# A change to a kernel

A Trainium2 kernel in raw Bass. Each change is traced through the code before it is run; then its result is given, and at the end why.

## The inputs

From the reference program:

~~~python
D_MODEL = 1024
BATCH = 1
SEQ = 256
DEPTH = 2
CHUNK = 64
HEAD_DIM = 64
ATT_HEADS = 8
ATT_KV_HEADS = 2
ATT_GROUP = ATT_HEADS // ATT_KV_HEADS
WINDOW = 128
WIN_CHUNKS = WINDOW // CHUNK
RET_HEADS = 4
RET_QK_DIM = 64
RET_V_DIM = 128
D_ATT = ATT_HEADS * HEAD_DIM
D_KV = ATT_KV_HEADS * HEAD_DIM
D_RQK = RET_HEADS * RET_QK_DIM
D_RET = RET_HEADS * RET_V_DIM
D_MIX = D_ATT + D_RET
D_IN = D_ATT + 2 * D_KV + 2 * D_RQK + 2 * D_RET
SPLIT_POINTS = [D_ATT, D_ATT + D_KV, D_ATT + 2 * D_KV, D_ATT + 2 * D_KV + D_RQK,
                D_ATT + 2 * D_KV + 2 * D_RQK, D_ATT + 2 * D_KV + 2 * D_RQK + D_RET]
N_BUCKETS = 32
MAX_DISTANCE = 128
D_FF = 2816
N_EXPERTS = 8
TOP_K = 2
N_DENSE = (DEPTH + 1) // 2
N_MOE = DEPTH // 2
EPS = 1e-6
NEG = -1e30
kernel_name = "hybrid_swa_sink_retention_moe_block"
f32 = jnp.float32
_drawn_inputs = setup_inputs
def setup_inputs(seed: int = 0) -> dict:
    key = jax.random.key(seed)
    ks = jax.random.split(key, 16)
    nrm = lambda k, shape, scale: jax.random.normal(k, shape, f32) * scale
    return {
        "x": nrm(ks[0], (BATCH, SEQ, D_MODEL), 1.0),
        "ln_mix": 1.0 + nrm(ks[1], (DEPTH, D_MODEL), 0.02),
        "w_in": nrm(ks[2], (DEPTH, D_MODEL, D_IN), D_MODEL ** -0.5),
        "w_out": nrm(ks[3], (DEPTH, D_MIX, D_MODEL), D_MIX ** -0.5),
        "rel_bias_table": nrm(ks[4], (N_BUCKETS, ATT_HEADS), 0.5),
        "sinks": nrm(ks[5], (DEPTH, ATT_HEADS), 1.0),
        "ln_ffn": 1.0 + nrm(ks[6], (DEPTH, D_MODEL), 0.02),
        "ffn_w_gate": nrm(ks[7], (N_DENSE, D_MODEL, D_FF), D_MODEL ** -0.5),
        "ffn_w_up": nrm(ks[8], (N_DENSE, D_MODEL, D_FF), D_MODEL ** -0.5),
        "ffn_w_down": nrm(ks[9], (N_DENSE, D_FF, D_MODEL), D_FF ** -0.5),
        "router_w": nrm(ks[10], (N_MOE, D_MODEL, N_EXPERTS), D_MODEL ** -0.5),
        "exp_w_gate": nrm(ks[11], (N_MOE, N_EXPERTS, D_MODEL, D_FF), D_MODEL ** -0.5),
        "exp_w_up": nrm(ks[12], (N_MOE, N_EXPERTS, D_MODEL, D_FF), D_MODEL ** -0.5),
        "exp_w_down": nrm(ks[13], (N_MOE, N_EXPERTS, D_FF, D_MODEL), D_FF ** -0.5),
        "ln_final": 1.0 + nrm(ks[14], (D_MODEL,), 0.02),
    }
def setup_inputs(seed=0):
    import zlib
    import numpy as np
    out = dict(_drawn_inputs(seed))
    spreads = {}
    factors = {'sinks': 3.158, 'ln_final': 2.878}
    for name, (base, spread) in spreads.items():
        noise = np.random.default_rng([zlib.crc32(name.encode()), seed]).standard_normal(out[name].shape)
        drawn = base * np.exp(spread * noise) if base else spread * noise
        out[name] = __import__('jax').numpy.asarray(drawn.astype(out[name].dtype))
    for name, factor in factors.items():
        out[name] = (out[name] * factor).astype(out[name].dtype)
    return out
~~~

## The kernel

This version passes the check below. Parts that the changes do not touch are left out, as marked.

~~~python
from contextlib import ExitStack
import numpy as np
import concourse.bass as bass
from concourse import mybir
F32 = mybir.dt.float32
F32R = mybir.dt.float32r
I32 = mybir.dt.int32
ALU = mybir.AluOpType
ACT = mybir.ActivationFunctionType
AX = mybir.AxisListType.X
P = 128
SEQ, D_MODEL, DEPTH = 256, 1024, 2
TT = SEQ // P
DK = D_MODEL // P
CHUNK, HEAD_DIM = 64, 64
NCH = SEQ // CHUNK
ATT_HEADS, KV_HEADS = 8, 2
PAIRS = ATT_HEADS // 2
RET_HEADS, RET_V = 4, 128
D_ATT = ATT_HEADS * HEAD_DIM
D_IN = 2304
COL_K, COL_V = 512, 640
COL_RQ, COL_RV, COL_RG = 768, 1280, 1792
N_BUCKETS, MAX_DISTANCE = 32, 128
D_FF = 2816
N_EXPERTS = 8
EPS = 1e-6
NEG = -1e30
REL = 192
UNIT = 2048
PIECE = UNIT // 2
RING = 11
HIGHS, LOWS = 6, 3
IN_N = 256
IN_UNITS = D_IN // IN_N
OUT_UNITS = DK // 2
FC = 256
NJ = D_FF // FC
FT = D_FF // P
GU_UNITS = 2 * NJ
DOWN_UNITS = FT // 2
FFN_UNITS = GU_UNITS + DOWN_UNITS
FFN_PIECES = 2 * FFN_UNITS
GU_PIECES = 2 * GU_UNITS
MIX_UNITS = IN_UNITS + OUT_UNITS
MIX_PIECES = 2 * MIX_UNITS
FRONT_UNITS = 2 * MIX_UNITS + FFN_UNITS
FRONT_PIECES = 2 * FRONT_UNITS
IN_PIECES = 2 * IN_UNITS
PROB_TURN, RET_TURN, ATT_OUT, RET_OUT, YR_TURN = 12, 13, 14, 17, 20
RET_SCORE = {15: (0, 1), 16: (2, 3)}
SPREAD_BANKS = (4, 5, 2, 3)
C_ID, C_IOTA, C_TRI, C_ONE, C_DEC = 0, 128, 256, 384, 512
C_COS = C_DEC + RET_HEADS * 256
C_SIN = C_COS + TT * 64
C_RANK = C_SIN + TT * 64
C_FOLD = C_RANK + TT * N_EXPERTS
C_ALL = C_FOLD + N_EXPERTS
CHOSEN = 1000.0
def by_pool(p):
    return p % 4 == 3
def lows(p, first=0):
    if p < first:
        done = [-sum(by_pool(q) == b for q in range(p + 1, first)) for b in (False, True)]
    else:
        done = [sum(by_pool(q) == b for q in range(first, p + 1)) for b in (False, True)]
    return done
def constants():
# ... lines 69 to 74 left out
    c[0:2 * N_EXPERTS, C_FOLD:C_FOLD + N_EXPERTS] = np.tile(np.eye(N_EXPERTS), (2, 1))
# ... lines 76 to 82 left out
    sign = np.tile([-1.0, 1.0], 32)
# ... lines 84 to 89 left out
def bucket_rows():
    rel = np.arange(REL) - 127
    half = N_BUCKETS // 2
    exact = half // 2
    dist = np.abs(rel)
    ratio = np.log(np.maximum(dist, 1).astype(np.float32) / np.float32(exact)).astype(np.float32)
    large = exact + (ratio / np.float32(np.log(MAX_DISTANCE / exact)) * np.float32(half - exact)).astype(np.int32)
    bucket = np.where(rel > 0, half, 0) + np.where(dist < exact, dist, np.minimum(large, half - 1))
    return (np.arange(N_BUCKETS)[:, None] == bucket[None, :]).astype(np.float32)
class Chain:
    def __init__(self, eng, sem):
        self.eng, self.sem, self.n = eng, sem, 0
    def __call__(self, ins):
        self.n += 1
        ins.then_inc(self.sem, 1)
        self.eng.wait_ge(self.sem, self.n)
    def also(self, ins):
        self.n += 1
        ins.then_inc(self.sem, 1)
def trunk(nc, x, ln_mix, w_in, w_out, rel_bias_table, sinks, ln_ffn, ffn_w_gate, ffn_w_up, ffn_w_down,
          router_w, exp_w_gate, exp_w_up, exp_w_down, ln_final, consts, buckets, out):
    with ExitStack() as ctx:
        def sb(name, shape, dt=F32):
            return ctx.enter_context(nc.sbuf_tensor(name, shape, dt))
        def sem(name):
            return ctx.enter_context(nc.semaphore(name))
# ... lines 116 to 118 left out
        x_sb = sb("x_sb", [P, TT, D_MODEL])
        aT_hi = sb("aT_hi", [P, DK, SEQ], F32R)
        aT_lo = sb("aT_lo", [P, DK, SEQ], F32R)
# ... lines 122 to 124 left out
        rstd = sb("rstd", [P, 3, 2])
# ... lines 126 to 147 left out
        def at(name, offset, shape, dt=F32):
            return nc.alloc_sbuf_tensor_at(name, shape, dt, offset=base_of + offset)
        y = at("y", 0, [P, TT, D_MODEL])
        xg_hi = at("xg_hi", 0, [P, TT, D_MODEL], F32R)
        xg = at("xg", 18432, [P, TT, D_MODEL])
# ... lines 153 to 175 left out
        gain = at("gain", 43008, [P, D_MODEL])
# ... lines 177 to 182 left out
        pick = at("pick", 32768, [P, TT, P], F32R)
# ... lines 184 to 186 left out
        psum = ctx.enter_context(nc.psum_tensor("psum", [P, 8, 512], F32))
        def bank(b):
            return psum[:, b, :]
        def turned(n, k):
            b = ((0, 1, 4, 5) if n == 2 else (0, 1, 2, 3))[k // 2]
            return psum[:, b, (k % 2) * SEQ:(k % 2 + 1) * SEQ]
        def gain_of(n, k):
            col = ((n % 2) * DEPTH + n // 2) * DK + k
            return gain_col[:, col:col + 1]
        def proj_bank(layer, u, t):
            return 4 + (2 * u + t + 2 * layer) % 4
        def xg_lo(t, k):
            return (aT_hi, aT_lo)[t][:, k, P:2 * P]
# ... lines 200 to 203 left out
        skew = nc.dram_tensor("skew", [ATT_HEADS, 64, REL], F32, kind="Internal").ap()
# ... lines 205 to 211 left out
        gain_landed, rw_landed = sem("gain_landed"), sem("rw_landed")
# ... lines 213 to 215 left out
        xg_made, xg_hi_made, xg_lo_made, router_done, lgT_out = (
            sem("xg_made"), sem("xg_hi_made"), sem("xg_lo_made"), sem("router_done"), sem("lgT_out"))
        squared, var_made, root_made = sem("squared"), sem("var_made"), sem("root_made")
        rstd_made = sem("rstd_made")
        h_turned, h_hi, h_lo = sem("h_turned"), sem("h_hi"), sem("h_lo")
# ... lines 221 to 230 left out
        x_added = sem("x_added")
# ... lines 232 to 237 left out
        picked, gathered, g_hi, g_lo = sem("picked"), sem("gathered"), sem("g_hi"), sem("g_lo")
        pick_turned, put_ready = sem("pick_turned"), sem("put_ready")
        put_cleared = sem("put_cleared")
        oe_hi_made, oe_lo_made, spread = sem("oe_hi_made"), sem("oe_lo_made"), sem("spread")
        banks_cleared, rstd_e_made = sem("banks_cleared"), sem("rstd_e_made")
        out_made, out_written = sem("out_made"), sem("out_written")
        vec_links, pool_links = sem("vec_links"), sem("pool_links")
        front = []
        for layer in range(DEPTH):
# ... lines 247 to 251 left out
        def landed_by(kind):
            return 32 if kind == "gu" else 16
# ... lines 254 to 264 left out
        def wait_lows(eng, p, lead=(0, 0), first=0):
            b = by_pool(p)
            eng.wait_ge((lo_vec, lo_pool)[b], lead[b] + lows(p, first)[b])
        assert FRONT_PIECES % 4 == FFN_PIECES % 4 and FFN_UNITS % RING == 0
        assert FFN_PIECES % HIGHS == 0 and FFN_PIECES % LOWS == 0
        def high_slot(p):
            return w_hi[:, (p - FRONT_PIECES) % HIGHS, :]
        def low_slot(p):
            return w_lo[:, (p - FRONT_PIECES) % LOWS, :]
        def raw_piece(slot, half):
            return raw[:, slot, half * PIECE:(half + 1) * PIECE]
        def high_part(act, p):
            if p >= FRONT_PIECES:
                return
            if p % 2 == 0:
                act.wait_ge(raw_landed[(p // 2) % RING], front_landed[p // 2])
            if p >= HIGHS:
                act.wait_ge(piece_used, p - HIGHS + 1)
            nc.scalar.activation(high_slot(p), raw_piece((p // 2) % RING, p % 2), ACT.Copy).then_inc(hi_made, 1)
        def low_part(eng, p, pool):
            if p >= FRONT_PIECES or by_pool(p) != pool:
                return
            eng.wait_ge(hi_made, p + 1)
            if p >= LOWS:
                eng.wait_ge(piece_used, p - LOWS + 1)
            eng.tensor_tensor(low_slot(p), raw_piece((p // 2) % RING, p % 2),
                              high_slot(p).bitcast(F32), ALU.subtract).then_inc((lo_vec, lo_pool)[pool], 1)
        def high_part_e(act, i, q):
            if q >= FFN_PIECES:
                return
            slot = e_slot[q // 2]
            if q % 2 == 0:
                act.wait_ge(raw_landed[slot], e_total[slot] * i + (front_total[slot] + e_landed[q // 2]))
            act.wait_ge(piece_used, FFN_PIECES * i + (FRONT_PIECES + q - HIGHS + 1))
            nc.scalar.activation(w_hi[:, q % HIGHS, :], raw_piece(slot, q % 2), ACT.Copy).then_inc(hi_made, 1)
        def low_part_e(eng, i, q, pool):
            if q >= FFN_PIECES or by_pool(q) != pool:
                return
            eng.wait_ge(hi_made, FFN_PIECES * i + (FRONT_PIECES + q + 1))
            eng.wait_ge(piece_used, FFN_PIECES * i + (FRONT_PIECES + q - LOWS + 1))
            eng.tensor_tensor(w_lo[:, q % LOWS, :], raw_piece(e_slot[q // 2], q % 2),
                              w_hi[:, q % HIGHS, :].bitcast(F32), ALU.subtract).then_inc((lo_vec, lo_pool)[pool], 1)
        block = ctx.enter_context(nc.Block())
        @block.sync
        def _(sp):
            def load(kind, slot, u, gate, up, down):
                if kind == "gu":
                    j, half = u // 2, u % 2
                    dst = raw[:, slot, :].rearrange("p (k g n) -> p k g n", k=4, g=2)
                    for g, w in enumerate((gate, up)):
                        src = w[half * 4 * P:(half + 1) * 4 * P, j * FC:(j + 1) * FC]
                        sp.dma_start(dst[:, :, g, :], src.rearrange("(k p) n -> p k n", p=P)).then_inc(raw_landed[slot], 16)
                else:
                    dst = raw[:, slot, :].rearrange("p (k n) -> p k n", k=2)
                    src = down[u * 2 * P:(u + 1) * 2 * P, :]
                    sp.dma_start(dst, src.rearrange("(k p) n -> p k n", p=P)).then_inc(raw_landed[slot], 16)
            def load_x(h):
                cols = slice(512 * h, 512 * (h + 1))
                sp.dma_start(x_sb[:, :, cols], x[0, :, cols].rearrange("(t p) d -> p t d", p=P)).then_inc(x_landed[h], 16)
# ... lines 324 to 350 left out
            def load_expert(i, e):
                for m in range(FFN_UNITS):
                    slot = e_slot[m]
                    freed = []
                    for half in range(2):
                        q = 2 * (m - RING) + half
                        b = by_pool(q % FFN_PIECES)
                        if q >= 0:
                            rel = lows(q)[b]
                        else:
                            rel = lows(FFN_PIECES + q, FFN_PIECES)[b]
                        freed.append(((lo_vec, lo_pool)[b], sp.to_reg(lows_e[b] * i + (lows_front[b] + rel))))
                    for s, value in freed:
                        sp.wait_ge(s, value)
                    if m < GU_UNITS:
                        j, hf = m // 2, m % 2
                        dst = raw[:, slot, :].rearrange("p (k g n) -> p k g n", k=4, g=2)
                        for g, w in enumerate((exp_w_gate, exp_w_up)):
                            src = w[0, bass.ds(e, 1), hf * 4 * P:(hf + 1) * 4 * P, j * FC:(j + 1) * FC]
                            sp.dma_start(dst[:, :, g, :], src.rearrange("e (k p) n -> p (e k) n", p=P)).then_inc(raw_landed[slot], 16)
                    else:
                        u = m - GU_UNITS
                        dst = raw[:, slot, :].rearrange("p (k n) -> p k n", k=2)
                        src = exp_w_down[0, bass.ds(e, 1), u * 2 * P:(u + 1) * 2 * P, :]
                        sp.dma_start(dst, src.rearrange("e (k p) n -> p (e k) n", p=P)).then_inc(raw_landed[slot], 16)
            with sp.Fori(0, N_EXPERTS) as i:
                load_expert(i, i)
            sp.wait_ge(route_ready, 1)
            n = sp.value_load(passes_i[0:1, 0:1], min_val=1, max_val=2)
            with sp.If(n > 1):
                with sp.Fori(N_EXPERTS, 2 * N_EXPERTS) as i:
                    load_expert(i, i - N_EXPERTS)
            with sp.Else():
                pass
            for t in range(TT):
                sp.wait_ge(out_made, t + 1)
                sp.dma_start(out[0, t * P:(t + 1) * P, :], y[:, t, :]).then_inc(out_written, 16)
            sp.wait_ge(out_written, 16 * TT)
        @block.gpsimd
        def _(pool):
            pool.dma_start(sink_all[:], sinks.rearrange("l h -> (l h)").partition_broadcast(P)).then_inc(sinks_landed, 16)
# ... lines 392 to 435 left out
            pool.wait_ge(gain_landed, 16)
            pool.wait_ge(x_added, 12)
            for t in range(TT):
                pool.tensor_tensor(xg[:, t, :], x_sb[:, t, :], gain[:], ALU.mult).then_inc(xg_made, 1)
            pool.wait_ge(router_done, 1)
            for t in range(TT):
                pool.wait_ge(xg_hi_made, t + 1)
                pool.tensor_tensor((aT_hi, aT_lo)[t][:, :, P:2 * P], xg[:, t, :].rearrange("p (k d) -> p k d", d=P),
                                   xg_hi[:, t, :].bitcast(F32).rearrange("p (k d) -> p k d", d=P), ALU.subtract).then_inc(xg_lo_made, 1)
            pool.wait_ge(xg_made, TT)
            pool.dma_start(gain[:], ln_final.partition_broadcast(P)).then_inc(gain_landed, 16)
            pool.wait_ge(route_ready, 1)
            n = pool.value_load(passes_i[0:1, 0:1], min_val=1, max_val=2)
            with pool.Fori(0, n * N_EXPERTS) as i:
                for q in range(FFN_PIECES):
                    low_part_e(pool, i, q, True)
        @block.scalar
        def _(act):
            high = lambda p: high_part(act, p)
            act.dma_start(cst[:, 0:P], consts[:, 0:P]).then_inc(i_landed, 16)
            act.dma_start(gain_rows[2 * DK:4 * DK, :], ln_ffn.rearrange("l (k d) -> (l k) d", d=P)).then_inc(g_landed, 16)
            act.dma_start(bucket_sb[:], buckets).then_inc(t_landed, 16)
            def norm_squares(n):
                if n == 0:
                    for h in range(2):
                        act.wait_ge(x_landed[h], 16)
                elif n < 4:
                    act.wait_ge(x_added, 4 * n)
                for t in range(TT):
                    nc.scalar.activation(squares[:, t, :], x_sb[:, t, :], ACT.Square,
                                         accum_out=ssum[:, t:t + 1]).then_inc(squared, 1)
            def norm_root(n):
                act.wait_ge(var_made, n + 1)
                nc.scalar.activation(rstd[:, 1, :], rstd[:, 0, :], ACT.Sqrt).then_inc(root_made, 1)
            def turned_high(n, tiles=range(DK)):
                for k in tiles:
                    if k % 2 == 0:
                        act.wait_ge(h_turned, 4 * n + k // 2 + 1)
                    nc.scalar.activation(aT_hi[:, k, :], turned(n, k), ACT.Copy, scale=gain_of(n, k)).then_inc(h_hi, 1)
# ... lines 475 to 563 left out
                def dense_high(j):
                    act.wait_ge(hid_turned, j + 1)
                    nc.scalar.activation(hdT_hi[:, 2 * j:2 * j + 2, :], bank(4 + j % 2).rearrange("p (k t) -> p k t", k=2),
                                         ACT.Copy).then_inc(hidT_hi, 1)
# ... lines 568 to 584 left out
            for t in range(TT):
                act.wait_ge(xg_made, t + 1)
                nc.scalar.activation(xg_hi[:, t, :], xg[:, t, :], ACT.Copy).then_inc(xg_hi_made, 1)
            act.wait_ge(gap_made, 1)
            nc.scalar.activation(rc[4][:], rc[3][:], ACT.Exp).then_inc(e2_made, 1)
            act.wait_ge(route_ready, 1)
            n_pass = act.value_load(passes_i[0:1, 0:1], min_val=1, max_val=2)
            def gather_high(i):
                act.wait_ge(gathered, i + 1)
                for b in range(2):
                    ins = nc.scalar.activation(aT_hi[:, 4 * b:4 * b + 4, 0:P], bank(2 + b).rearrange("p (k t) -> p k t", k=4), ACT.Copy)
                    ins.then_inc(g_hi, 1)
            def output_high(i):
                act.wait_ge(piece_used, FFN_PIECES * i + FRONT_PIECES)
                for b in range(2):
                    nc.scalar.activation(oe_hi[:, 512 * b:512 * (b + 1)], bank(6 + b), ACT.Copy).then_inc(oe_hi_made, 1)
            with act.Fori(0, n_pass * N_EXPERTS) as i:
                nc.scalar.activation(table_first[:], ssum[:, 0:1], ACT.Silu)
                for q in range(HIGHS):
                    if q == 2:
                        gather_high(i)
                    if q == HIGHS - 1:
                        act.wait_ge(banks_cleared, 1)
                        output_high(i)
                    high_part_e(act, i, q)
                for q in range(FFN_PIECES):
                    j = q // 4
                    if q < GU_PIECES and q % 4 == 3:
# ... lines 613 to 615 left out
                        if j >= 2:
                            act.wait_ge(e_turned, NJ * i + (j - 1))
                        nc.scalar.activation(hid_e[:, j % 2, :], psum[:, j % 2, 0:FC], ACT.Silu, scale=rstd_e[:]).then_inc(e_gate, 1)
                    if q % 4 == 1 and 1 <= j <= NJ:
                        act.wait_ge(e_turned, NJ * i + j)
                        nc.scalar.activation(heT_hi[:, 2 * (j - 1):2 * j, :], psum[:, 4 + (j - 1) % 2, 0:256].rearrange("p (k t) -> p k t", k=2),
                                             ACT.Copy).then_inc(e_hi, 1)
                    if q == 9:
                        act.wait_ge(pick_turned, i + 1)
                        nc.scalar.activation(put[:], psum[:, 2, 0:TT * P], ACT.Copy).then_inc(put_ready, 1)
                    high_part_e(act, i, q + HIGHS)
            output_high(n_pass * N_EXPERTS)
            nc.scalar.activation(table_first[:], rstd[:, 0, 0:1], ACT.Sqrt)
            for t in range(TT):
                act.wait_ge(x_added, n_pass * (4 * N_EXPERTS) + (16 + 2 * (t - 1)))
                nc.scalar.activation(squares[:, t, :], x_sb[:, t, :], ACT.Square, accum_out=ssum[:, t:t + 1]).then_inc(squared, 1)
            for t in range(TT):
                act.wait_ge(var_made, 5 + t)
                nc.scalar.activation(rstd[:, 1, t:t + 1], rstd[:, 0, t:t + 1], ACT.Sqrt).then_inc(root_made, 1)
        @block.vector
        def _(dve):
            link = Chain(dve, vec_links)
            low = lambda p: low_part(dve, p, False)
            def factor(var, root, scratch, fac):
                link(dve.reciprocal(fac, root))
                link(dve.tensor_tensor(scratch, fac, fac, ALU.mult))
                link(dve.tensor_tensor(scratch, scratch, var, ALU.mult))
                link(dve.tensor_scalar(scratch, scratch, -0.5, 1.5, ALU.mult, ALU.add))
                return dve.tensor_tensor(fac, fac, scratch, ALU.mult)
            def norm_var(n):
                dve.wait_ge(squared, TT * (n + 1))
                dve.tensor_scalar(rstd[:, 0, :], ssum[:], 1.0 / D_MODEL, EPS, ALU.mult, ALU.add).then_inc(var_made, 1)
            def norm_factor(n):
                dve.wait_ge(root_made, n + 1)
                factor(rstd[:, 0, :], rstd[:, 1, :], newton[:, 0, 0:2], rstd[:, 2, :]).then_inc(rstd_made, 1)
                dve.wait_ge(rstd_made, n + 1)
            def turned_low(n, tiles=range(DK)):
                for k in tiles:
                    dve.wait_ge(h_hi, DK * n + (k | 1) + 1)
                    dve.scalar_tensor_tensor(out=aT_lo[:, k, :], in0=turned(n, k), scalar=gain_of(n, k), in1=aT_hi[:, k, :].bitcast(F32),
                                             op0=ALU.mult, op1=ALU.subtract).then_inc(h_lo, 1)
            def add_to_x(n, banks, last):
                for half in range(2):
                    for t in range(TT):
                        if 2 * half + t < 3:
                            dve.wait_ge(product_out, 3 * n + 2 * half + t + 1)
                        else:
                            dve.wait_ge(piece_used, last + 1)
                        xs = x_sb[:, t, 512 * half:512 * (half + 1)]
                        dve.tensor_tensor(xs, bank(banks[2 * t + half]), xs, ALU.add).then_inc(x_added, 1)
# ... lines 666 to 810 left out
            top1, col, top2, gap, e2, total, part1, part2, diff = (buf[:] for buf in rc)
            def wide(c):
                return c.unsqueeze(2).to_broadcast([P, TT, N_EXPERTS])
            def first_largest(values, top, hot):
                link(dve.tensor_reduce(top, values, AX, ALU.max))
                link(dve.tensor_tensor(tmp, values, wide(top), ALU.is_equal))
                link(dve.tensor_tensor(tmp, tmp, order, ALU.mult))
                link(dve.tensor_reduce(col, tmp, AX, ALU.max))
                link(dve.tensor_tensor(hot, tmp, wide(col), ALU.is_equal))
            first_largest(lg, top1, hot1)
# ... lines 821 to 824 left out
            norm_factor(3)
            dve.tensor_tensor(gap, diff, rstd[:, 2, :], ALU.mult).then_inc(gap_made, 1)
            dve.wait_ge(mask_made, 1)
            dve.wait_ge(ranked, 1)
# ... lines 829 to 831 left out
            def mark_slots(i):
                for t in range(TT):
                    slot = posx[:, t, i:i + 1] if isinstance(i, int) else posx[:, t, bass.ds(i, 1)]
                    dve.tensor_scalar(pick[:, t, :], iota, slot, None, ALU.is_equal).then_inc(picked, 1)
            def gather_low(i):
                for b in range(2):
                    dve.wait_ge(g_hi, 2 * i + (b + 1))
                    dve.tensor_tensor(aT_lo[:, 4 * b:4 * b + 4, 0:P], bank(2 + b).rearrange("p (k t) -> p k t", k=4),
                                      aT_hi[:, 4 * b:4 * b + 4, 0:P].bitcast(F32), ALU.subtract).then_inc(g_lo, 1)
            def rstd_low(i):
                dve.wait_ge(gathered, i + 1)
                dve.tensor_copy(rstd_e[:], psum[:, 5, 300:301]).then_inc(rstd_e_made, 1)
            def output_low(i):
                for b in range(2):
                    dve.wait_ge(oe_hi_made, 2 * i + (b + 1))
                    cols = slice(512 * b, 512 * (b + 1))
                    dve.tensor_tensor(oe_lo[:, cols], bank(6 + b), oe_hi[:, cols].bitcast(F32), ALU.subtract).then_inc(oe_lo_made, 1)
            def add_output(i):
                dve.wait_ge(x_added, 4 * i + 12)
                for t in range(TT):
                    for half in range(2):
                        dve.wait_ge(spread, 4 * i + (2 * t + half + 1))
                        xs = x_sb[:, t, 512 * half:512 * (half + 1)]
                        dve.scalar_tensor_tensor(out=xs, in0=bank(SPREAD_BANKS[2 * t + half]), scalar=gatex[:, t, bass.ds(i, 1)], in1=xs,
                                                 op0=ALU.mult, op1=ALU.add).then_inc(x_added, 1)
            mark_slots(0)
            link.also(dve.tensor_scalar(posx[:, :, 8:16], posx[:, :, 0:8], -float(P), None, ALU.add))
# ... lines 859 to 871 left out
            dve.wait_ge(route_ready, 1)
            n_pass = dve.value_load(passes_i[0:1, 0:1], min_val=1, max_val=2)
            with dve.Fori(0, n_pass * N_EXPERTS) as i:
                rstd_low(i)
                gather_low(i)
                for q in range(LOWS):
                    low_part_e(dve, i, q, False)
                output_low(i)
                for q in range(FFN_PIECES):
# ... lines 881 to 887 left out
                    if q % 4 == 1 and 1 <= j <= NJ:
                        dve.wait_ge(e_hi, NJ * i + j)
                        cols = slice(2 * (j - 1), 2 * j)
                        dve.tensor_tensor(heT_lo[:, cols, :], psum[:, 4 + (j - 1) % 2, 0:256].rearrange("p (k t) -> p k t", k=2),
                                          heT_hi[:, cols, :].bitcast(F32), ALU.subtract).then_inc(e_lo, 1)
                    if q == 48:
                        dve.wait_ge(pick_turned, i + 1)
# ... lines 895 to 898 left out
            add_output(turns)
            dve.wait_ge(x_added, n_pass * (4 * N_EXPERTS) + 16)
            dve.wait_ge(gain_landed, 32)
            for t in range(TT):
                one = slice(t, t + 1)
                dve.wait_ge(squared, 4 * TT + t + 1)
                dve.tensor_scalar(rstd[:, 0, one], ssum[:, one], 1.0 / D_MODEL, EPS, ALU.mult, ALU.add).then_inc(var_made, 1)
                dve.wait_ge(root_made, 5 + t)
                factor(rstd[:, 0, one], rstd[:, 1, one], newton[:, 0, one], rstd[:, 2, one]).then_inc(rstd_made, 1)
                dve.wait_ge(rstd_made, 5 + t)
                dve.scalar_tensor_tensor(out=y[:, t, :], in0=x_sb[:, t, :], scalar=rstd[:, 2, one], in1=gain[:],
                                         op0=ALU.mult, op1=ALU.mult).then_inc(out_made, 1)
        @block.tensor
        def _(pe):
            def turn(dst, src):
                return pe.matmul(dst, src, ident, is_transpose=True, start=True, stop=True, skip_group_check=True)
            def mm(dst, a, b, start, stop):
                return pe.matmul(dst, a, b, start=start, stop=stop, skip_group_check=True)
            def turn_h(n):
                for half in range(2):
                    if n == 0:
                        pe.wait_ge(x_landed[half], 16)
                    for t in range(TT):
                        if n > 0:
                            pe.wait_ge(x_added, 4 * (n - 1) + 2 * half + t + 1)
                        for k in range(4 * half, 4 * half + 4):
                            ins = turn(turned(n, k)[:, t * P:(t + 1) * P], x_sb[:, t, k * P:(k + 1) * P])
                            if t == 1 and k % 2 == 1:
                                ins.then_inc(h_turned, 1)
                    if n == 0 and half == 0:
                        pe.wait_ge(g_landed, 32)
                        pe.matmul(psum[:, 7, 2 * REL:2 * REL + 4 * DK], gain_rows[:], ident[0:4 * DK, 0:4 * DK], is_transpose=True,
                                  start=True, stop=True, skip_group_check=True).then_inc(gain_turned, 1)
            def piece(p, products, i=None, each=False):
                r = p if i is not None else p - FRONT_PIECES
                high, low = w_hi[:, r % HIGHS, :], w_lo[:, r % LOWS, :]
                if i is None:
                    pe.wait_ge(hi_made, p + 1)
                else:
                    pe.wait_ge(hi_made, FFN_PIECES * i + (FRONT_PIECES + p + 1))
                for dst, hi, lo, cols, start, stop in products:
                    mm(dst, hi, high[:, cols], start, False)
                    mm(dst, lo, high[:, cols], False, False)
                if i is None:
                    wait_lows(pe, p)
                else:
                    b = by_pool(p)
                    pe.wait_ge((lo_vec, lo_pool)[b], lows_e[b] * i + (lows_front[b] + lows(p)[b]))
                for n, (dst, hi, lo, cols, start, stop) in enumerate(products):
                    ins = mm(dst, hi, low[:, cols], False, stop)
                    if each and n < len(products) - 1:
                        ins.then_inc(product_out, 1)
                ins.then_inc(piece_used, 1)
            pe.wait_ge(i_landed, 16)
            first = 0
            for layer in range(DEPTH):
# ... lines 955 to 962 left out
                for s in range(MIX_PIECES):
                    if s < IN_PIECES:
                        u, half = s // 2, s % 2
                        if s < 2:
                            pe.wait_ge(h_hi, 2 * DK * layer + 4 * (s + 1))
                            pe.wait_ge(h_lo, 2 * DK * layer + 4 * (s + 1))
                        if s == 2 and layer == 0:
                            pe.wait_ge(rows_out, 2)
                        if half == 0 and u >= 2:
                            pe.wait_ge(proj_act, IN_UNITS * layer + u - 1)
                            pe.wait_ge(proj_vec, IN_UNITS * layer + u - 1)
                        prods = []
                        for t in range(TT):
                            for k in range(4):
                                kk = 4 * half + k
                                toks = slice(t * P, (t + 1) * P)
                                prods.append((psum[:, proj_bank(layer, u, t), 0:IN_N], aT_hi[:, kk, toks], aT_lo[:, kk, toks],
                                              slice(k * IN_N, (k + 1) * IN_N), kk == 0, kk == DK - 1))
                        piece(first + s, prods)
                    else:
                        k = s - IN_PIECES
                        if k == 0:
# ... lines 985 to 1079 left out
                for s in range(FFN_PIECES):
                    j = s // 4
                    if s < GU_PIECES:
                        if s in (0, 2, 3):
                            pe.wait_ge(h_hi, DK + max(4, 2 * (s + 1)))
                            pe.wait_ge(h_lo, DK + max(4, 2 * (s + 1)))
                        if s % 4 == 0 and j >= 2:
                            pe.wait_ge(hid_made, 2 * (j - 1))
                        prods = []
                        for t in range(TT):
                            for k in range(2):
                                kk = 2 * (s % 4) + k
                                toks = slice(t * P, (t + 1) * P)
                                prods.append((bank((2 * j + t) % 4), aT_hi[:, kk, toks], aT_lo[:, kk, toks],
                                              slice(512 * k, 512 * (k + 1)), kk == 0, kk == DK - 1))
                        piece(first + s, prods)
                    else:
                        ft = s - GU_PIECES
                        if ft == 0:
# ... lines 1099 to 1136 left out
            mm(psum[:, 5, 8:24], ones, mask3[:, 0:16], False, False)
            mm(psum[:, 5, 16:24], ones, mask3[:, 0:8], False, True).then_inc(ranked, 1)
            def gather(count):
                pe.wait_ge(picked, count)
                for t in range(TT):
                    mm(psum[:, 5, 300:301], pick[:, t, :].bitcast(F32), rstd[:, 2, t:t + 1], t == 0, t == TT - 1)
                for part in range(2):
                    for k in range(DK):
                        dst = psum[:, 2 + k // 4, (k % 4) * P:(k % 4 + 1) * P]
                        for t in range(TT):
                            tokens = xg_lo(t, k) if part else xg_hi[:, t, k * P:(k + 1) * P]
                            first_one, last_one = part == t == k % 4 == 0, part == t == 1 and k % 4 == 3
                            ins = mm(dst, tokens, pick[:, t, :], first_one, last_one)
                    if part == 0:
                        pe.wait_ge(xg_lo_made, TT)
                ins.then_inc(gathered, 1)
            def spread_out(i):
                pe.wait_ge(oe_hi_made, 2 * i + 2)
                pe.wait_ge(oe_lo_made, 2 * i + 2)
                for t in range(TT):
                    for half in range(2):
                        cols = slice(512 * half, 512 * (half + 1))
                        b = SPREAD_BANKS[2 * t + half]
                        mm(bank(b), put[:, t * P:(t + 1) * P], oe_hi[:, cols], True, False)
                        mm(bank(b), put[:, t * P:(t + 1) * P], oe_lo[:, cols], False, True).then_inc(spread, 1)
            pe.wait_ge(rstd_made, 4)
            pe.wait_ge(xg_hi_made, TT)
            gather(2)
            pe.wait_ge(put_cleared, 3)
            for b in range(2):
                ins = mm(bank(6 + b), put[:, 0:P], oe_hi[:, 512 * b:512 * (b + 1)], True, True)
            ins.then_inc(banks_cleared, 1)
            pe.wait_ge(route_ready, 1)
            n_pass = pe.value_load(passes_i[0:1, 0:1], min_val=1, max_val=2)
            with pe.Fori(0, n_pass * N_EXPERTS) as i:
                pe.wait_ge(g_hi, 2 * i + 2)
                pe.wait_ge(g_lo, 2 * i + 2)
                for q in range(FFN_PIECES):
                    j = q // 4
                    if q < GU_PIECES:
                        if q % 4 == 0 and j >= 2:
                            pe.wait_ge(e_hid, NJ * i + (j - 1))
                        prods = []
# ... lines 1180 to 1212 left out
                        pe.wait_ge(e_hi, NJ * i + (NJ - 1))
                        pe.wait_ge(e_lo, NJ * i + (NJ - 1))
                        gather(2 * i + 4)
            spread_out(n_pass * N_EXPERTS)
_INS = ["x", "ln_mix", "w_in", "w_out", "rel_bias_table", "sinks", "ln_ffn", "ffn_w_gate", "ffn_w_up", "ffn_w_down",
        "router_w", "exp_w_gate", "exp_w_up", "exp_w_down", "ln_final"]
def kernel(**inputs):
    import concourse.bacc as bacc
    from concourse.bass_utils import run_bass_kernel_spmd
    nc = bacc.Bacc("TRN2", target_bir_lowering=False, num_devices=1)
    arrays = {f"in_{name}": np.ascontiguousarray(inputs[name]) for name in _INS}
    arrays["const_tables"] = constants()
    arrays["const_buckets"] = bucket_rows()
    args = [nc.dram_tensor(name, a.shape, mybir.dt.from_np(a.dtype), kind="ExternalInput").ap() for name, a in arrays.items()]
    out = nc.dram_tensor("out", (1, SEQ, D_MODEL), F32, kind="ExternalOutput").ap()
    trunk(nc, *args, out)
    r = run_bass_kernel_spmd(nc, [arrays], core_ids=[0])
    return r.results[0]["out"]
~~~

## The check

Each version is built for the chip and then run in the instruction-level simulator with its race detector on. The run must end, and the outputs must be finite and agree with the reference within bounds. A version can fail by a data race, a semaphore race, a deadlock, NaN or inf, wrong values, a read of memory that it has not written, or a refusal by the build. The simulator fills memory that was never written with NaN and refuses most reads of bytes that still belong to an earlier tile.

## Change 1, to the kernel above

~~~diff
--- before.py
+++ after.py
@@ -239,8 +239,8 @@
         pick_turned, put_ready = sem("pick_turned"), sem("put_ready")
         put_cleared = sem("put_cleared")
         oe_hi_made, oe_lo_made, spread = sem("oe_hi_made"), sem("oe_lo_made"), sem("spread")
-        banks_cleared, rstd_e_made = sem("banks_cleared"), sem("rstd_e_made")
-        out_made, out_written = sem("out_made"), sem("out_written")
+        banks_cleared, rstd_gathered, rstd_e_made = sem("banks_cleared"), sem("rstd_gathered"), sem("rstd_e_made")
+        out_made0, out_made1, out_written = sem("out_made0"), sem("out_made1"), sem("out_written")
         vec_links, pool_links = sem("vec_links"), sem("pool_links")
         front = []
         for layer in range(DEPTH):
@@ -382,10 +382,13 @@
                     load_expert(i, i - N_EXPERTS)
             with sp.Else():
                 pass
-            for t in range(TT):
-                sp.wait_ge(out_made, t + 1)
-                sp.dma_start(out[0, t * P:(t + 1) * P, :], y[:, t, :]).then_inc(out_written, 16)
-            sp.wait_ge(out_written, 16 * TT)
+            sp.wait_ge(out_made0, 1)
+            sp.dma_start(out[0, 0:P, :], y[:, 0, :]).then_inc(out_written, 16)
+            for half in range(2):
+                cols = slice(512 * half, 512 * (half + 1))
+                sp.wait_ge(out_made1, half + 1)
+                sp.dma_start(out[0, P:2 * P, cols], y[:, 1, cols]).then_inc(out_written, 16)
+            sp.wait_ge(out_written, 48)
         @block.gpsimd
         def _(pool):
             pool.dma_start(sink_all[:], sinks.rearrange("l h -> (l h)").partition_broadcast(P)).then_inc(sinks_landed, 16)
@@ -449,6 +452,9 @@
             with pool.Fori(0, n * N_EXPERTS) as i:
                 for q in range(FFN_PIECES):
                     low_part_e(pool, i, q, True)
+            pool.wait_ge(gain_landed, 32)
+            pool.wait_ge(x_added, n * (4 * N_EXPERTS) + 14)
+            pool.tensor_tensor(xg[:, 0, :], x_sb[:, 0, :], gain[:], ALU.mult).then_inc(xg_made, 1)
         @block.scalar
         def _(act):
             high = lambda p: high_part(act, p)
@@ -590,10 +596,10 @@
             act.wait_ge(route_ready, 1)
             n_pass = act.value_load(passes_i[0:1, 0:1], min_val=1, max_val=2)
             def gather_high(i):
-                act.wait_ge(gathered, i + 1)
                 for b in range(2):
-                    ins = nc.scalar.activation(aT_hi[:, 4 * b:4 * b + 4, 0:P], bank(2 + b).rearrange("p (k t) -> p k t", k=4), ACT.Copy)
-                    ins.then_inc(g_hi, 1)
+                    act.wait_ge(gathered, 2 * i + (b + 1))
+                    nc.scalar.activation(aT_hi[:, 4 * b:4 * b + 4, 0:P], bank(2 + b).rearrange("p (k t) -> p k t", k=4),
+                                         ACT.Copy).then_inc(g_hi, 1)
             def output_high(i):
                 act.wait_ge(piece_used, FFN_PIECES * i + FRONT_PIECES)
                 for b in range(2):
@@ -629,9 +635,11 @@
             for t in range(TT):
                 act.wait_ge(x_added, n_pass * (4 * N_EXPERTS) + (16 + 2 * (t - 1)))
                 nc.scalar.activation(squares[:, t, :], x_sb[:, t, :], ACT.Square, accum_out=ssum[:, t:t + 1]).then_inc(squared, 1)
-            for t in range(TT):
                 act.wait_ge(var_made, 5 + t)
                 nc.scalar.activation(rstd[:, 1, t:t + 1], rstd[:, 0, t:t + 1], ACT.Sqrt).then_inc(root_made, 1)
+            act.wait_ge(xg_made, TT + 1)
+            act.wait_ge(rstd_made, 5)
+            nc.scalar.activation(y[:, 0, :], xg[:, 0, :], ACT.Copy, scale=rstd[:, 2, 0:1]).then_inc(out_made0, 1)
         @block.vector
         def _(dve):
             link = Chain(dve, vec_links)
@@ -813,8 +821,10 @@
                 return c.unsqueeze(2).to_broadcast([P, TT, N_EXPERTS])
             def first_largest(values, top, hot):
                 link(dve.tensor_reduce(top, values, AX, ALU.max))
-                link(dve.tensor_tensor(tmp, values, wide(top), ALU.is_equal))
-                link(dve.tensor_tensor(tmp, tmp, order, ALU.mult))
+                for t in range(TT):
+                    step = link if t == TT - 1 else link.also
+                    step(dve.scalar_tensor_tensor(out=tmp[:, t, :], in0=values[:, t, :], scalar=top[:, t:t + 1], in1=order[:, t, :],
+                                                  op0=ALU.is_equal, op1=ALU.mult))
                 link(dve.tensor_reduce(col, tmp, AX, ALU.max))
                 link(dve.tensor_tensor(hot, tmp, wide(col), ALU.is_equal))
             first_largest(lg, top1, hot1)
@@ -833,13 +843,12 @@
                 for t in range(TT):
                     slot = posx[:, t, i:i + 1] if isinstance(i, int) else posx[:, t, bass.ds(i, 1)]
                     dve.tensor_scalar(pick[:, t, :], iota, slot, None, ALU.is_equal).then_inc(picked, 1)
-            def gather_low(i):
-                for b in range(2):
-                    dve.wait_ge(g_hi, 2 * i + (b + 1))
-                    dve.tensor_tensor(aT_lo[:, 4 * b:4 * b + 4, 0:P], bank(2 + b).rearrange("p (k t) -> p k t", k=4),
-                                      aT_hi[:, 4 * b:4 * b + 4, 0:P].bitcast(F32), ALU.subtract).then_inc(g_lo, 1)
+            def gather_low(i, b):
+                dve.wait_ge(g_hi, 2 * i + (b + 1))
+                dve.tensor_tensor(aT_lo[:, 4 * b:4 * b + 4, 0:P], bank(2 + b).rearrange("p (k t) -> p k t", k=4),
+                                  aT_hi[:, 4 * b:4 * b + 4, 0:P].bitcast(F32), ALU.subtract).then_inc(g_lo, 1)
             def rstd_low(i):
-                dve.wait_ge(gathered, i + 1)
+                dve.wait_ge(rstd_gathered, i + 1)
                 dve.tensor_copy(rstd_e[:], psum[:, 5, 300:301]).then_inc(rstd_e_made, 1)
             def output_low(i):
                 for b in range(2):
@@ -872,9 +881,11 @@
             dve.wait_ge(route_ready, 1)
             n_pass = dve.value_load(passes_i[0:1, 0:1], min_val=1, max_val=2)
             with dve.Fori(0, n_pass * N_EXPERTS) as i:
+                gather_low(i, 0)
+                low_part_e(dve, i, 0, False)
+                gather_low(i, 1)
                 rstd_low(i)
-                gather_low(i)
-                for q in range(LOWS):
+                for q in range(1, LOWS):
                     low_part_e(dve, i, q, False)
                 output_low(i)
                 for q in range(FFN_PIECES):
@@ -906,8 +917,10 @@
                 dve.wait_ge(root_made, 5 + t)
                 factor(rstd[:, 0, one], rstd[:, 1, one], newton[:, 0, one], rstd[:, 2, one]).then_inc(rstd_made, 1)
                 dve.wait_ge(rstd_made, 5 + t)
-                dve.scalar_tensor_tensor(out=y[:, t, :], in0=x_sb[:, t, :], scalar=rstd[:, 2, one], in1=gain[:],
-                                         op0=ALU.mult, op1=ALU.mult).then_inc(out_made, 1)
+            for half in range(2):
+                cols = slice(512 * half, 512 * (half + 1))
+                dve.scalar_tensor_tensor(out=y[:, 1, cols], in0=x_sb[:, 1, cols], scalar=rstd[:, 2, 1:2], in1=gain[:, cols],
+                                         op0=ALU.mult, op1=ALU.mult).then_inc(out_made1, 1)
         @block.tensor
         def _(pe):
             def turn(dst, src):
@@ -929,15 +942,19 @@
                         pe.wait_ge(g_landed, 32)
                         pe.matmul(psum[:, 7, 2 * REL:2 * REL + 4 * DK], gain_rows[:], ident[0:4 * DK, 0:4 * DK], is_transpose=True,
                                   start=True, stop=True, skip_group_check=True).then_inc(gain_turned, 1)
-            def piece(p, products, i=None, each=False):
+            def piece(p, products, i=None, each=False, tiles=None):
                 r = p if i is not None else p - FRONT_PIECES
                 high, low = w_hi[:, r % HIGHS, :], w_lo[:, r % LOWS, :]
                 if i is None:
                     pe.wait_ge(hi_made, p + 1)
                 else:
                     pe.wait_ge(hi_made, FFN_PIECES * i + (FRONT_PIECES + p + 1))
-                for dst, hi, lo, cols, start, stop in products:
+                for n, (dst, hi, lo, cols, start, stop) in enumerate(products):
+                    if tiles:
+                        pe.wait_ge(h_hi, tiles[n])
                     mm(dst, hi, high[:, cols], start, False)
+                    if tiles:
+                        pe.wait_ge(h_lo, tiles[n])
                     mm(dst, lo, high[:, cols], False, False)
                 if i is None:
                     wait_lows(pe, p)
@@ -963,22 +980,20 @@
                 for s in range(MIX_PIECES):
                     if s < IN_PIECES:
                         u, half = s // 2, s % 2
-                        if s < 2:
-                            pe.wait_ge(h_hi, 2 * DK * layer + 4 * (s + 1))
-                            pe.wait_ge(h_lo, 2 * DK * layer + 4 * (s + 1))
                         if s == 2 and layer == 0:
                             pe.wait_ge(rows_out, 2)
                         if half == 0 and u >= 2:
                             pe.wait_ge(proj_act, IN_UNITS * layer + u - 1)
                             pe.wait_ge(proj_vec, IN_UNITS * layer + u - 1)
-                        prods = []
-                        for t in range(TT):
-                            for k in range(4):
+                        prods, tiles = [], []
+                        for k in range(4):
+                            for t in range(TT):
                                 kk = 4 * half + k
                                 toks = slice(t * P, (t + 1) * P)
+                                tiles.append(2 * DK * layer + kk + 1)
                                 prods.append((psum[:, proj_bank(layer, u, t), 0:IN_N], aT_hi[:, kk, toks], aT_lo[:, kk, toks],
                                               slice(k * IN_N, (k + 1) * IN_N), kk == 0, kk == DK - 1))
-                        piece(first + s, prods)
+                        piece(first + s, prods, tiles=tiles if u == 0 else None)
                     else:
                         k = s - IN_PIECES
                         if k == 0:
@@ -1080,19 +1095,19 @@
                 for s in range(FFN_PIECES):
                     j = s // 4
                     if s < GU_PIECES:
-                        if s in (0, 2, 3):
-                            pe.wait_ge(h_hi, DK + max(4, 2 * (s + 1)))
-                            pe.wait_ge(h_lo, DK + max(4, 2 * (s + 1)))
                         if s % 4 == 0 and j >= 2:
                             pe.wait_ge(hid_made, 2 * (j - 1))
-                        prods = []
+                        prods, tiles = [], []
                         for t in range(TT):
                             for k in range(2):
                                 kk = 2 * (s % 4) + k
                                 toks = slice(t * P, (t + 1) * P)
+                                tiles.append(DK + max(kk + 1, 2 * t + 2))
                                 prods.append((bank((2 * j + t) % 4), aT_hi[:, kk, toks], aT_lo[:, kk, toks],
                                               slice(512 * k, 512 * (k + 1)), kk == 0, kk == DK - 1))
-                        piece(first + s, prods)
+                        if s == 4:
+                            pe.wait_ge(h_lo, 2 * DK)
+                        piece(first + s, prods, tiles=tiles if j == 0 else None)
                     else:
                         ft = s - GU_PIECES
                         if ft == 0:
@@ -1138,8 +1153,6 @@
             mm(psum[:, 5, 16:24], ones, mask3[:, 0:8], False, True).then_inc(ranked, 1)
             def gather(count):
                 pe.wait_ge(picked, count)
-                for t in range(TT):
-                    mm(psum[:, 5, 300:301], pick[:, t, :].bitcast(F32), rstd[:, 2, t:t + 1], t == 0, t == TT - 1)
                 for part in range(2):
                     for k in range(DK):
                         dst = psum[:, 2 + k // 4, (k % 4) * P:(k % 4 + 1) * P]
@@ -1147,10 +1160,16 @@
                             tokens = xg_lo(t, k) if part else xg_hi[:, t, k * P:(k + 1) * P]
                             first_one, last_one = part == t == k % 4 == 0, part == t == 1 and k % 4 == 3
                             ins = mm(dst, tokens, pick[:, t, :], first_one, last_one)
+                            if last_one:
+                                ins.then_inc(gathered, 1)
                     if part == 0:
                         pe.wait_ge(xg_lo_made, TT)
-                ins.then_inc(gathered, 1)
-            def spread_out(i):
+                for t in range(TT):
+                    ins = mm(psum[:, 5, 300:301], pick[:, t, :].bitcast(F32), rstd[:, 2, t:t + 1], t == 0, t == TT - 1)
+                ins.then_inc(rstd_gathered, 1)
+            def spread_out(i, final=False):
+                if not final:
+                    pe.wait_ge(rstd_e_made, i + 1)
                 pe.wait_ge(oe_hi_made, 2 * i + 2)
                 pe.wait_ge(oe_lo_made, 2 * i + 2)
                 for t in range(TT):
@@ -1169,10 +1188,11 @@
             pe.wait_ge(route_ready, 1)
             n_pass = pe.value_load(passes_i[0:1, 0:1], min_val=1, max_val=2)
             with pe.Fori(0, n_pass * N_EXPERTS) as i:
-                pe.wait_ge(g_hi, 2 * i + 2)
-                pe.wait_ge(g_lo, 2 * i + 2)
                 for q in range(FFN_PIECES):
                     j = q // 4
+                    if q in (0, 2):
+                        pe.wait_ge(g_hi, 2 * i + (q // 2 + 1))
+                        pe.wait_ge(g_lo, 2 * i + (q // 2 + 1))
                     if q < GU_PIECES:
                         if q % 4 == 0 and j >= 2:
                             pe.wait_ge(e_hid, NJ * i + (j - 1))
@@ -1213,7 +1233,7 @@
                         pe.wait_ge(e_hi, NJ * i + (NJ - 1))
                         pe.wait_ge(e_lo, NJ * i + (NJ - 1))
                         gather(2 * i + 4)
-            spread_out(n_pass * N_EXPERTS)
+            spread_out(n_pass * N_EXPERTS, final=True)
 _INS = ["x", "ln_mix", "w_in", "w_out", "rel_bias_table", "sinks", "ln_ffn", "ffn_w_gate", "ffn_w_up", "ffn_w_down",
         "router_w", "exp_w_gate", "exp_w_up", "exp_w_down", "ln_final"]
 def kernel(**inputs):
~~~

### Trace

1. The hunks in order.
   - Semaphores: `rstd_gathered` is new, and `out_made` splits into `out_made0` and `out_made1`.
   - Sync: three output DMAs on `out_written`, total 48.
   - Pool: a late `xg[:, 0, :] = x_sb * gain`, with an increment of `xg_made`.
   - Scalar: `gather_high` waits on `gathered` per bank. The final square and root are interleaved. `y[:, 0, :]` is written from `xg`.
   - Vector: `first_largest` is fused per `t`. `gather_low(i, b)` is split, `rstd_low` waits on `rstd_gathered`, the order at the top of the trip changes, and `y[:, 1, cols]` is written in halves.
   - Tensor: `piece` takes `tiles` and waits on `h_hi` and `h_lo` per product. The mix products loop `k` outside `t`. The dense FFN gets `tiles` for `j == 0` and a wait at `s == 4`. `gather` moves the `rstd` products last, `spread_out` waits on `rstd_e_made`, and the `g_hi`/`g_lo` waits fall at q = 0 and 2.

2. Output tail counts. `x_added` is 12 before the experts, and each `add_output` adds 4. After `add_output(turns)` it is 4*turns+16, with both halves of t=0 added at 4*turns+14. Pool waits for `n * 32 + 14`, so the `x_sb[:, 0, :]` it reads is final. `gain_landed` 32 covers the second gain load.
   `xg_made` reaches 3, the value Scalar waits for. `rstd_made` is 4 from the front and 5 after the factor of t=0. The sync engine's total is 3*16=48. The pieces of `y` are disjoint.

3. Does Scalar's `y[:, 0, :]` overwrite `xg_hi` (both at offset 0) while TensorE still gathers? `rstd_made` 5 follows `x_added`, which follows `spread`. The last `spread_out` is issued after the last gather, and the Trainium skill (TensorE page) states that matmuls start and complete in program order. The reads are therefore over. The full placement around `xg` at 18432 is left out and decides nothing here.

4. Can Scalar and Vector lock in the tail? Scalar squares t=0 (`squared` 9), waits for `var_made` 5, roots, then squares t=1. Vector makes `var_made` 5 after `squared` 9 and waits for `root_made` 5. The second trip uses 10, 6 and 6. Every value is produced before it is needed.

5. `first_largest`: t=0 goes through `link.also`, t=1 through `link`, whose wait covers both increments. `top[:, t:t+1]` is a [P,1] scalar, and the other operands are [P,8]. `(values == top) * order` gives what the two old instructions gave.

6. Gather. `last_one` holds at part 1, t 1, k=3 (bank 2) and k=7 (bank 3), two increments per gather. Trip 0 waits for 1 and 2, trip 7 for 15 and 16. When Scalar reads bank 2, later products go to bank 3 and bank 5.
   `rstd_low` waits on the last matmul of the gather, so a later `mark_slots` still follows all of the gather's reads of `pick`. The bank 5 column 300 read precedes Vector's low parts 1 and 2, the first of which TensorE needs before it completes q=1, and `spread_out` waits on it as well. q=0,1 use tiles 0-3 and q=2,3 use tiles 4-7, which matches the two `g_lo` waits.
   Could the new order on Vector block? `low_part_e(0)` needs `hi_made` for q=0, which Scalar issues before `gather_high`. It cannot.

7. Mix pieces: do the narrower waits expose a bank? In layer 0, `turned(0, k)` lies in banks 0-3, and `proj_bank` for u=0 gives 4 and 5. In layer 1, `turned(2, k)` lies in banks 0, 1, 4, 5, and u=0 goes to 4+(0+t+2)%4, banks 6 and 7. u=1 goes to 4 and 5, but by then piece s=1 has waited for `h_lo` 2*8+8=24, so tiles 4-7 have been read. The new k-outer order keeps one `start` per bank at kk=0. No turned tile is overwritten while it is read.

8. Dense FFN, n=1. `turned(1, k)` uses `(0, 1, 2, 3)[k // 2]`: tiles 0,1 in bank 0, tiles 2,3 in bank 1, and so on. The products write `bank((2 * j + t) % 4)`: for j=0, t=0 is bank 0 and t=1 is bank 1. The destinations are thus the banks that hold the turned tiles, so both readers must finish first.
   `tiles` for s=0 is 8+max(kk+1, 2t+2): 10, 10 for t=0 and 12, 12 for t=1. The numbers fit if both semaphores are waited on before the write.

9. Are both waited on? In `piece`:
   `pe.wait_ge(h_hi, tiles[n])`
   `mm(dst, hi, high[:, cols], start, False)`
   `pe.wait_ge(h_lo, tiles[n])`
   `mm(dst, lo, high[:, cols], False, False)`
   At s=0, n=0 the first matmul goes out on `h_hi` >= 10 alone, writing `bank(0)` in all 512 columns with `start` True. Vector's `turned_low` for k=0 waits for `h_hi` 8*1+(0|1)+1 = 10, the same value. It then reads `in0=turned(n, k)`, columns 0-255 of bank 0, and for k=1 columns 256-511. Only afterwards does `h_lo` become 9 and 10. The write and these reads are released by the same increment.

10. Does another wait order them? The removed waits `h_hi` and `h_lo` at DK+4 stood before any FFN matmul and were that order. `hi_made` at p+1 comes from Scalar, and `high_part` waits on `raw_landed` and `piece_used`, neither of which follows this norm's `turned_low`. `wait_lows` stands after the high products. `h_lo` 8 from the previous norm covers other tiles. The new `pe.wait_ge(h_lo, 2 * DK)` at s=4 protects banks 2 and 3 only.
   The turn on TensorE precedes Vector's read and cannot order a later write after it. Lines just before this loop are left out, but the old explicit wait sat inside the loop, and nothing printed replaces it.

11. The same gap repeats at n=2: `h_hi` 12 releases a write of bank 1, with `h_lo` known only to be 10, while Vector may still read tiles 2 and 3 there. The Trainium skill (PSUM page) calls a TensorE write beside a VectorE read in one bank and quadrant a collision, and the bytes here are the same too. Besides the race, `aT_lo` could take product values in place of turned ones.

12. Weighing: the gather, tail and mix changes close on counted waits. The dense FFN's first high products overwrite banks 0 and 1 with no order against `turned_low`. It is met in layer 0, before any expert work, and does not depend on data. The forecast is a report of the race detector on PSUM bank 0 or 1.

Verdict before the run: it fails with a data race (chance of passing: 4 in 100).

### Result

The version failed with a data race.

~~~text
PsumBankConflict: PSUM bank conflict (core 0): PE WRITE(psum) and the earlier DVE READ(psum) both use PSUM bank 0, partitions 0-31, and nothing orders them: the earlier instruction is DVE instruction #104 and engine PE is only synchronized with DVE instructions through #102.
Prior Instruction I-2709 : DVE TensorScalarPtr wait:S[h_hi]>=10 out=[dt.float32r@aT_lo_set+256:[[2048, 128], [1, 256]]] in=[dt.float32@psum_set+256:[[4096, 128], [1, 256]], dt.float32@gain_col_set+17:[[32, 128], [1, 1]], dt.float32@aT_hi_set+256:[[2048, 128], [1, 256]]] op0=AluOpType.mult reverse0=False op1=AluOpType.subtract reverse1=False apply_transpose=False is_tensor_scalar_addr=False is_scalar_tensor_tensor=True is_tensor_tensor_scan=False negate_second_output=False  update:S[h_lo]++1
Current Instruction I-4592 :  PE Matmult wait:S[h_hi]>=10 out=[dt.float32@psum_set:[[4096, 128], [1, 512]]] in=[dt.float32r@w_hi_set+4096:[[6144, 128], [1, 512]], dt.float32r@aT_hi_set:[[2048, 128], [1, 128]]] start_tensor_calc=True stop_tensor_calc=False tile_size=(128, 128) tile_position=(0, 0) 
~~~

## Trying a fix

Step 9 found it. The message's write of 512 columns of bank 0 is its n=0 matmul, waiting on `h_hi` 10. DVE #104, reading `psum_set+256` with `gain_col_set+17`, is `turned_low` for k=1, n=1; PE is synchronized only through #102. Step 11's bank 1 is mended too.

~~~diff
--- before.py
+++ after.py
@@ -953,4 +953,6 @@
                     if tiles:
                         pe.wait_ge(h_hi, tiles[n])
+                        if start:
+                            pe.wait_ge(h_lo, tiles[n])
                     mm(dst, hi, high[:, cols], start, False)
                     if tiles:
~~~

The first write of bank 0 now follows `h_lo` 10 and that of bank 1 follows `h_lo` 12, so both tiles of each bank have been read. Banks 2 and 3 keep the wait for 16. The old code waited for 12 before any of these products, so no deadlock is expected; the mix pieces wait only for tile 0's low part slightly earlier. The main risk is a later fault in the expert gather or output tail that this one hid. Chance of passing: 85 in 100.

The patched version passed the check.

The pass bears out that `h_lo` before a `start` product orders the banks' last readers; the patched version was not run on a chip. It cures the fault at both banks, 0 and 1. In the mix pieces `start` adds order not needed: tile 0's first high product waits for its low part, though its destination holds no turned tile. That small overlap is given up; the split waits otherwise stay.

## Why change 1 failed

The rule is that a product which overwrites a bank waits for every engine that still reads the bank, as well as for its own operands. It follows from the bank map of step 8 and the wait order in `piece`. Before the change, the `h_hi` and `h_lo` waits at DK+4 = 12 stood ahead of the first dense product and covered both banks.

On a chip (not run), the PSUM page says a TensorE write beside a VectorE read in one bank and quadrant raises `PSUM_COLLISION` and can return wrong data. The bytes overlap as well, so `aT_lo` could be wrong.

The trace in hindsight. The cause was reached. Step 9 decided it, on the bank map of step 8, and both hold. Recounted: 8+4 = 12 for the removed waits, tiles 10, 10, 12, 12 at s=0, 16+8 = 24 in step 7.

The result settles the doubt of step 10, whether a left-out line orders the pair: none does. The second place, bank 1 at n=2 in step 11, is not named by the message; the patched version closes it with `h_lo` 12 before the write. The pass agrees with steps 2 to 7 in the simulator only. Step 3 left part of the placement open.

To carry over. When a wait before a group of matmuls is split by operand, check what each matmul overwrites as well as what it reads: if its destination bank still holds another engine's source, the wait for that reader must come before the first write of that bank, which need not be the first matmul of the group (bank 1 is first written at n=2).
